# Layer-0 sample experts summed on the Vector engine, with the tile tags and the order of the layer-1 gate setup rearranged

A Trainium2 kernel in Tile, reviewed for correctness before it was run.

## The reference

~~~python
import jax, jax.numpy as jnp
from jax import lax
import numpy as np
D_MODEL = 1024
BATCH = 1
SEQ = 512
DEPTH = 2
DEC_BATCH = 8
DEC_SEQ = 16
PAST_LEN = 512
CHUNK = 64
N_EVEN = (DEPTH + 1) // 2
N_ODD = DEPTH // 2
RMS_EPS = 1e-6
CONV_DIM = D_MODEL // 2
CONV_WIDTH = 3
N_Q_HEADS = 8
N_KV_HEADS = 2
HEAD_DIM = 64
GQA_GROUP = N_Q_HEADS // N_KV_HEADS
ATTN_DIM = N_Q_HEADS * HEAD_DIM
KV_DIM = N_KV_HEADS * HEAD_DIM
WINDOW = 128
WINDOW_CHUNKS = WINDOW // CHUNK
BAND_KEYS = (WINDOW_CHUNKS + 1) * CHUNK
EVEN_SPLITS = [CONV_DIM, 2 * CONV_DIM, 3 * CONV_DIM, 3 * CONV_DIM + ATTN_DIM, 3 * CONV_DIM + ATTN_DIM + KV_DIM]
EVEN_IN_DIM = 3 * CONV_DIM + ATTN_DIM + 2 * KV_DIM
EVEN_MIX_DIM = CONV_DIM + ATTN_DIM
HGRN_EXPAND = 128
HGRN_HEADS = D_MODEL // HGRN_EXPAND
HGRN_DK = HGRN_EXPAND
HGRN_DV = D_MODEL // HGRN_HEADS
HGRN_BLOCK = 16
PEER_HEADS = 8
PEER_NKEYS = 128
PEER_N_EXPERTS = PEER_NKEYS * PEER_NKEYS
PEER_DKEY = 256
PEER_HALF = PEER_DKEY // 2
PEER_TOPK = 16
PEER_TOKEN_BLOCK = 128
kernel_name = 'hybrid_streaming_conv_swa_hgrn2_peer_step'
def rmsnorm(x, g):
    xf = x.astype(jnp.float32)
    y = xf * lax.rsqrt(jnp.mean(xf * xf, axis=-1, keepdims=True) + RMS_EPS)
    return (y * g.astype(jnp.float32)).astype(x.dtype)
def short_conv(u, buf, w):
    t = u.shape[1]
    up = jnp.concatenate([buf.astype(u.dtype), u], axis=1)
    y = w[0] * up[:, 0:t]
    for j in range(1, CONV_WIDTH):
        y = y + w[j] * up[:, j:j + t]
    return y, up[:, -(CONV_WIDTH - 1):]
def sink_attend(s, v, sinks, eq):
    sk = sinks.astype(jnp.float32).reshape(N_KV_HEADS, GQA_GROUP, 1, 1)
    m = jnp.maximum(jnp.max(s, axis=-1, keepdims=True), sk)
    p = jnp.exp(s - m)
    p = p / (jnp.sum(p, axis=-1, keepdims=True) + jnp.exp(sk - m))
    return jnp.einsum(eq, p.astype(v.dtype), v)
def swa_prompt(q, k, v, sinks):
    b, t = q.shape[:2]
    nc = t // CHUNK
    qc = q.reshape(b, nc, CHUNK, N_KV_HEADS, GQA_GROUP, HEAD_DIM)
    def band(z):
        zc = z.reshape(b, nc, CHUNK, N_KV_HEADS, HEAD_DIM)
        zp = jnp.pad(zc, ((0, 0), (WINDOW_CHUNKS, 0), (0, 0), (0, 0), (0, 0)))
        return jnp.concatenate([zp[:, j:j + nc] for j in range(WINDOW_CHUNKS + 1)], axis=2)
    kb, vb = band(k), band(v)
    key_chunk = jnp.arange(nc)[:, None] + (jnp.arange(BAND_KEYS) // CHUNK)[None, :] - WINDOW_CHUNKS
    valid = key_chunk >= 0
    s = jnp.einsum('bcqkgd,bcskd->bckgqs', qc, kb, preferred_element_type=jnp.float32) * (HEAD_DIM ** -0.5)
    s = jnp.where(valid[None, :, None, None, None, :], s, -jnp.inf)
    o = sink_attend(s, vb, sinks, 'bckgqs,bcskd->bcqkgd')
    return o.reshape(b, t, ATTN_DIM)
def swa_sample(q, k, v, k_cache, v_cache, sinks):
    b, t = q.shape[:2]
    kk = jnp.concatenate([k_cache.astype(k.dtype), k], axis=1)
    vv = jnp.concatenate([v_cache.astype(v.dtype), v], axis=1)
    qg = q.reshape(b, t, N_KV_HEADS, GQA_GROUP, HEAD_DIM)
    s = jnp.einsum('bqkgd,bskd->bkgqs', qg, kk, preferred_element_type=jnp.float32) * (HEAD_DIM ** -0.5)
    o = sink_attend(s, vv, sinks, 'bkgqs,bskd->bqkgd')
    return o.reshape(b, t, ATTN_DIM), kk[:, -WINDOW:], vv[:, -WINDOW:]
def even_mixer(xn, conv_buf, k_cache, v_cache, w_in, w_conv, q_gain, k_gain, sinks, w_out):
    b, t, _ = xn.shape
    z = xn @ w_in
    bg, cg, h, q, k, v = jnp.split(z, EVEN_SPLITS, axis=-1)
    conv_out, new_conv = short_conv(cg * h, conv_buf, w_conv)
    a_out = bg * conv_out
    q = rmsnorm(q.reshape(b, t, N_Q_HEADS, HEAD_DIM), q_gain)
    k = rmsnorm(k.reshape(b, t, N_KV_HEADS, HEAD_DIM), k_gain)
    v = v.reshape(b, t, N_KV_HEADS, HEAD_DIM)
    if k_cache is None:
        o = swa_prompt(q, k, v, sinks)
        new_k, new_v = k[:, -WINDOW:], v[:, -WINDOW:]
    else:
        o, new_k, new_v = swa_sample(q, k, v, k_cache, v_cache, sinks)
    mix = jnp.concatenate([a_out, o], axis=-1) @ w_out
    return mix, new_conv, new_k, new_v
def gla_blocks(q, k, v, logf, s0):
    b, t = q.shape[:2]
    L = HGRN_BLOCK
    n = -(-t // L)
    pad = n * L - t
    def blocks(z):
        zp = jnp.pad(z, ((0, 0), (0, pad), (0, 0), (0, 0)))
        return zp.reshape(b, n, L, z.shape[2], z.shape[3]).transpose(1, 0, 3, 2, 4)
    qb, kb, vb, fb = blocks(q), blocks(k), blocks(v), blocks(logf)
    causal = jnp.tril(jnp.ones((L, L), dtype=bool))
    def step(S, blk):
        qi, ki, vi, fi = blk
        cum = lax.cumsum(fi, axis=2)
        q_t = qi * jnp.exp(cum)
        k_t = ki * jnp.exp(-cum)
        A = jnp.where(causal, jnp.einsum('bhtd,bhsd->bhts', q_t, k_t), 0.0)
        o = jnp.einsum('bhts,bhse->bhte', A, vi) + jnp.einsum('bhtd,bhde->bhte', q_t, S)
        last = cum[:, :, -1:, :]
        S_new = jnp.exp(last[:, :, 0, :])[..., None] * S + jnp.einsum('bhsd,bhse->bhde', ki * jnp.exp(last - cum), vi)
        return S_new, o
    S, ob = lax.scan(step, s0, (qb, kb, vb, fb))
    o = ob.transpose(1, 0, 3, 2, 4).reshape(b, n * L, q.shape[2], v.shape[3])[:, :t]
    return o, S
def hgrn2_mixer(xn, state, w_in, lb_logits, layer, out_gain, w_out):
    b, t, _ = xn.shape
    z = xn @ w_in
    q, f, i, g = jnp.split(z, 4, axis=-1)
    lbs = jax.nn.softmax(lb_logits.astype(jnp.float32), axis=0)
    lbs = jnp.cumsum(lbs, axis=0) - lbs[0]
    lb = lbs[layer]
    fg = lb + (1.0 - lb) * jax.nn.sigmoid(f.astype(jnp.float32))
    logf = jnp.log(fg).reshape(b, t, HGRN_HEADS, HGRN_DK)
    kk = (1.0 - fg).reshape(b, t, HGRN_HEADS, HGRN_DK)
    qq = q.astype(jnp.float32).reshape(b, t, HGRN_HEADS, HGRN_DK)
    vv = i.astype(jnp.float32).reshape(b, t, HGRN_HEADS, HGRN_DV)
    o, S = gla_blocks(qq, kk, vv, logf, state.astype(jnp.float32))
    o = rmsnorm(o.reshape(b, t, D_MODEL).astype(xn.dtype), out_gain) * jax.nn.silu(g)
    return o @ w_out, S.astype(state.dtype)
def peer_ffn(xn, w_query, sub_keys, u_tab, v_tab):
    shape = xn.shape
    xf = xn.reshape(-1, D_MODEL)
    n = xf.shape[0]
    TB = PEER_TOKEN_BLOCK
    nb = -(-n // TB)
    xp = jnp.pad(xf, ((0, nb * TB - n), (0, 0))).reshape(nb, TB, D_MODEL)
    keys = sub_keys.astype(jnp.float32)
    def one_block(xb):
        q = (xb @ w_query).astype(jnp.float32).reshape(TB, PEER_HEADS, 2, PEER_HALF)
        s = jnp.einsum('thpd,hpkd->thpk', q, keys)
        sv, si = lax.top_k(s, PEER_TOPK)
        cand = sv[:, :, 0, :, None] + sv[:, :, 1, None, :]
        cand_idx = si[:, :, 0, :, None] * PEER_NKEYS + si[:, :, 1, None, :]
        cv, ci = lax.top_k(cand.reshape(TB, PEER_HEADS, PEER_TOPK * PEER_TOPK), PEER_TOPK)
        idx = jnp.take_along_axis(cand_idx.reshape(TB, PEER_HEADS, PEER_TOPK * PEER_TOPK), ci, axis=-1)
        gate = jax.nn.softmax(cv, axis=-1)
        u = jnp.take(u_tab, idx, axis=0)
        act = jax.nn.gelu(jnp.einsum('thkd,td->thk', u, xb).astype(jnp.float32), approximate=False)
        vr = jnp.take(v_tab, idx, axis=0)
        return jnp.einsum('thk,thkd->td', (gate * act).astype(xb.dtype), vr)
    y = lax.map(one_block, xp)
    return y.reshape(nb * TB, D_MODEL)[:n].reshape(shape)
def setup_inputs(seed: int = 0) -> dict:
    key = jax.random.key(seed)
    ks = jax.random.split(key, 22)
    f32 = jnp.float32
    def nrm(k, shape, scale):
        return scale * jax.random.normal(k, shape, f32)
    def gain(k, shape):
        return 1.0 + 0.01 * jax.random.normal(k, shape, f32)
    return {
        'x_prompt': nrm(ks[0], (BATCH, SEQ, D_MODEL), 1.0),
        'x_sample': nrm(ks[1], (DEC_BATCH, DEC_SEQ, D_MODEL), 1.0),
        'cache_conv': nrm(ks[2], (N_EVEN, DEC_BATCH, CONV_WIDTH - 1, CONV_DIM), 0.5),
        'cache_k': nrm(ks[3], (N_EVEN, DEC_BATCH, WINDOW, N_KV_HEADS, HEAD_DIM), 1.0),
        'cache_v': nrm(ks[4], (N_EVEN, DEC_BATCH, WINDOW, N_KV_HEADS, HEAD_DIM), 1.0),
        'state_hgrn': nrm(ks[5], (N_ODD, DEC_BATCH, HGRN_HEADS, HGRN_DK, HGRN_DV), 0.5),
        'norm_mix': gain(ks[6], (DEPTH, D_MODEL)),
        'norm_ffn': gain(ks[7], (DEPTH, D_MODEL)),
        'even_w_in': nrm(ks[8], (N_EVEN, D_MODEL, EVEN_IN_DIM), D_MODEL ** -0.5),
        'even_conv_w': nrm(ks[9], (N_EVEN, CONV_WIDTH, CONV_DIM), CONV_WIDTH ** -0.5),
        'even_q_gain': gain(ks[10], (N_EVEN, HEAD_DIM)),
        'even_k_gain': gain(ks[11], (N_EVEN, HEAD_DIM)),
        'even_sinks': nrm(ks[12], (N_EVEN, N_Q_HEADS), 0.5),
        'even_w_out': nrm(ks[13], (N_EVEN, EVEN_MIX_DIM, D_MODEL), EVEN_MIX_DIM ** -0.5),
        'hgrn_w_in': nrm(ks[14], (N_ODD, D_MODEL, 4 * D_MODEL), D_MODEL ** -0.5),
        'hgrn_lb': nrm(ks[15], (DEPTH, D_MODEL), 0.1),
        'hgrn_out_gain': gain(ks[16], (N_ODD, D_MODEL)),
        'hgrn_w_out': nrm(ks[17], (N_ODD, D_MODEL, D_MODEL), D_MODEL ** -0.5),
        'peer_w_query': nrm(ks[18], (DEPTH, D_MODEL, PEER_HEADS * PEER_DKEY), D_MODEL ** -0.5),
        'peer_sub_keys': nrm(ks[19], (DEPTH, PEER_HEADS, 2, PEER_NKEYS, PEER_HALF), PEER_HALF ** -0.5),
        'peer_u': nrm(ks[20], (DEPTH, PEER_N_EXPERTS, D_MODEL), D_MODEL ** -0.5),
        'peer_v': nrm(ks[21], (DEPTH, PEER_N_EXPERTS, D_MODEL), (PEER_HEADS * PEER_TOPK) ** -0.5),
    }
def reference(x_prompt, x_sample, cache_conv, cache_k, cache_v, state_hgrn, norm_mix, norm_ffn,
              even_w_in, even_conv_w, even_q_gain, even_k_gain, even_sinks, even_w_out,
              hgrn_w_in, hgrn_lb, hgrn_out_gain, hgrn_w_out,
              peer_w_query, peer_sub_keys, peer_u, peer_v):
    def run(x, conv_in, k_in, v_in, s_in):
        new_conv, new_k, new_v, new_s = [], [], [], []
        for l in range(DEPTH):
            j = l // 2
            xn = rmsnorm(x, norm_mix[l])
            if l % 2 == 0:
                mix, cb, kb, vb = even_mixer(
                    xn, conv_in[j], None if k_in is None else k_in[j], None if v_in is None else v_in[j],
                    even_w_in[j], even_conv_w[j], even_q_gain[j], even_k_gain[j], even_sinks[j], even_w_out[j])
                new_conv.append(cb)
                new_k.append(kb)
                new_v.append(vb)
            else:
                mix, sb = hgrn2_mixer(xn, s_in[j], hgrn_w_in[j], hgrn_lb, l, hgrn_out_gain[j], hgrn_w_out[j])
                new_s.append(sb)
            x = x + mix
            x = x + peer_ffn(rmsnorm(x, norm_ffn[l]), peer_w_query[l], peer_sub_keys[l], peer_u[l], peer_v[l])
        return x, jnp.stack(new_conv), jnp.stack(new_k), jnp.stack(new_v), jnp.stack(new_s)
    bp = x_prompt.shape[0]
    conv0 = jnp.zeros((N_EVEN, bp, CONV_WIDTH - 1, CONV_DIM), x_prompt.dtype)
    s0 = jnp.zeros((N_ODD, bp, HGRN_HEADS, HGRN_DK, HGRN_DV), x_prompt.dtype)
    y_prompt, conv_p, k_p, v_p, s_p = run(x_prompt, conv0, None, None, s0)
    y_sample, conv_s, k_s, v_s, s_s = run(x_sample, cache_conv, cache_k, cache_v, state_hgrn)
    return (y_prompt, y_sample, conv_p, k_p, v_p, s_p, conv_s, k_s, v_s, s_s)
_drawn_inputs = setup_inputs
def setup_inputs(seed=0):
    import zlib
    import numpy as np
    out = dict(_drawn_inputs(seed))
    spreads = {}
    factors = {'norm_mix': 3.361,
     'norm_ffn': 64.0,
     'even_q_gain': 38.638,
     'even_k_gain': 26.379,
     'even_sinks': 8.0,
     'hgrn_out_gain': 64.0}
    for name, (base, spread) in spreads.items():
        noise = np.random.default_rng([zlib.crc32(name.encode()), seed]).standard_normal(out[name].shape)
        drawn = base * np.exp(spread * noise) if base else spread * noise
        out[name] = __import__('jax').numpy.asarray(drawn.astype(out[name].dtype))
    for name, factor in factors.items():
        out[name] = (out[name] * factor).astype(out[name].dtype)
    return out
~~~

## The kernel before

This version passed the check below.

Parts that the change does not touch are left out, as marked.

~~~python
from contextlib import ExitStack
import concourse.bass as bass
import concourse.tile as tile
from concourse import mybir
from concourse._compat import with_exitstack
from concourse.masks import make_identity
F32 = mybir.dt.float32
F32R = mybir.dt.float32r
I32 = mybir.dt.int32
U32 = mybir.dt.uint32
U16 = mybir.dt.uint16
AF = mybir.ActivationFunctionType
OP = mybir.AluOpType
AX = mybir.AxisListType
EPS = 1e-6
NEG = -1e30
LOW = -3e38
NG = 6
NZ = 3
PACE = ((4,4,4,0)*10+(4,)*90,(3,))
THR = (1, 1, 1)
GM, GR, GS = ((4,),(1,)*40+(2,)*60), (8,8), (8,8)
KT = (1, 0)
LATER = 1000
ORDER = ('SSPSPSPSPSPPPPPPPPSPSPPPSPSPSPSS','SPPP'*50)
K0, SN = 56, (1,)
PS = 1000
SW2 = [('g', 'g', 'g')]
SB2 = ['s']
SW1, S1T = ('u4', 'uh', 'xa'), ('lay', 'lays', 'lay')
SHARE = (3, 3)
FR = (0, 1)
MK = 1
WB = dict(p=['y0','y1'],r=['y2','y3','s','y5'],o=['y4'])
KB = (0, 40)
LD = (1000, 0)
PO = (0, 1)
PEO = (0, 1)
LG = 4
DEEP = (54, 126)
LW = (1000, 1000)
RS = 0
SUM = dict(s=(None, "xn"), t=("vm", "vm"))
KQ = (-1, -1)
SC = (0, 1)
FE = ((12, 5, 72), (12, 8, 82))
class Group:
    def __init__(self, name, x, c0, n, tiles):
        self.name, self.x, self.c0, self.n, self.tiles = name, x, c0, n, tiles
    def xk(self, k):
        return self.x[:, k, self.c0:self.c0 + self.n]
@with_exitstack
def kernel_body(ctx: ExitStack, tc: tile.TileContext, t: dict):
    nc = tc.nc
    V, S, P, T, Y = nc.vector, nc.scalar, nc.gpsimd, nc.tensor, nc.sync
    con = ctx.enter_context(tc.tile_pool(name="con", bufs=1))
    sb = ctx.enter_context(tc.tile_pool(name="sb", bufs=1))
    ps = ctx.enter_context(tc.tile_pool(name="ps", bufs=1, space=bass.MemoryType.PSUM))
    dr = ctx.enter_context(tc.tile_pool(name="dr", bufs=1, space=bass.MemoryType.DRAM))
    BUFS = {"u4": 2, "uh": 2, "lo": 2, "v4": 4, "vh": 2, "w3": 2, "ge": 2, "g8": 2,
            "nat": 2, "g": NG, "sq": 2, "at": 2, "ai": 5, "vm": 1, "bt": 2, "bi": 2, "el": 2, "els": 2, "ln": 1,
            "gatea": 2, "mr": 1, "xa": 2, "xb": 4}
    def tl(tag, shape, dt=F32, name=None):
        return sb.tile(shape, dt, name=name or tag, tag=tag, bufs=BUFS.get(tag, 1))
    banks, turn = {}, {}
    def bank(tag):
        return ps.tile([128, 512], F32, name="p" + tag, tag=tag, bufs=1)
    def gps(who):
        turn[who] = turn.get(who, -1) + 1
        return bank(banks[who][turn[who] % len(banks[who])])
    cons = con.tile([128, 78], F32, name="cons")
    Y.dma_start(cons, t["cons"])
    gain = [cons[:, 8 * i:8 * i + 8] for i in range(4)]
    convw = cons[:, 32:44].rearrange("p (j c) -> p j c", c=4)
# ... lines 75 to 77 left out
    xs = con.tile([128, 8, 128], F32, name="xs")
    Y.dma_start(xs, t["xT"][:, :, 512:640])
    xp = con.tile([128, 8, 512], F32, name="xp")
    Y.dma_start(xp, t["xT"][:, :, 0:512])
    GP = Group("p", xp, 0, 512, [(128 * i, "p", i) for i in range(4)])
    GS_ = Group("s", xs, 0, 128, [(0, "s", 0)])
    GT = Group("t", xp, 0, 128, [(0, "p", 0)])
    GA = Group("a", xp, 128, 384, [(128 * i, "p", i + 1) for i in range(3)])
    ident = con.tile([128, 128], F32, name="ident")
    make_identity(nc, ident)
    identr = con.tile([128, 128], F32R, name="identr")
    V.tensor_copy(identr, ident)
    ones = con.tile([128, 128], F32, name="ones")
    V.memset(ones, 1.0)
    ones2 = con.tile([128, 128], F32, name="ones2")
# ... lines 93 to 95 left out
    iota = con.tile([128, 128], F32, name="iota")
    P.iota(iota, pattern=[[1, 128]], base=0, channel_multiplier=0, allow_small_or_imprecise_dtypes=True)
    iota16 = iota[:, 0:16]
    qgain8 = con.tile([128, 1], F32, name="qgain8")
    V.tensor_scalar(qgain8, cons[:, 44:45], 0.125, None, op0=OP.mult)
    kgain = cons[:, 45:46]
    blk = con.tile([128, 128], F32, name="blk")
# ... lines 103 to 108 left out
    trib = con.tile([128, 128], F32, name="trib")
    P.affine_select(trib, blk, pattern=[[1, 128]], compare_op=OP.is_ge, fill=0.0,
                    base=0, channel_multiplier=-1)
    pblk = con.tile([128, 8], F32, name="pblk")
    V.tensor_reduce(pblk, bview, axis=AX.X, op=OP.add)
    V.tensor_scalar(pblk, pblk, 1.0 / 16, None, op0=OP.mult)
    par = con.tile([128, 2], F32, name="par")
    V.tensor_reduce(par, pblk.rearrange("p (g e) -> p e g", e=2), axis=AX.X, op=OP.add)
    scanm = con.tile([128, 512], F32, name="scanm")
    V.memset(scanm, 1.0)
    V.memset(scanm[:, 0:512:16], 0.0)
    lbt = con.tile([128, 6, 8], F32, name="lbt")
# ... lines 121 to 127 left out
    V.tensor_tensor(lbt[:, 2], lbt[:, 2], lbt[:, 3], op=OP.mult)
    V.tensor_tensor(lbt[:, 4], lbt[:, 1], lbt[:, 2], op=OP.add)
    V.tensor_tensor(lbt[:, 4], lbt[:, 4], lbt[:, 1], op=OP.subtract)
    V.tensor_scalar(lbt[:, 5], lbt[:, 4], -1.0, 1.0, op0=OP.mult, op1=OP.add)
    lb, oml = lbt[:, 4], lbt[:, 5]
    place = con.tile([128, 2], F32, name="place")
    P.iota(place[:, 0:1], pattern=[[1, 1]], base=0, channel_multiplier=1, allow_small_or_imprecise_dtypes=True)
    for g in range(3):
        V.tensor_scalar(place[:, 1:2], place[:, 0:1], g * (32.0 * 128 * 128) + 32, 32.0 * 128 * 128 - 32,
                        op0=OP.is_ge, op1=OP.mult)
        V.tensor_tensor(place[:, 0:1], place[:, 0:1], place[:, 1:2], op=OP.add)
    gz = dr.tile([4, 128, 128, 32], F32, name="gz", tag="gz", bufs=1)
    zero = con.tile([128, 256], F32, name="zero")
    stone = con.tile([1, 1], F32, name="stone")
    fills = []
    def cleared():
        while mark[0] is None:
            yield 1
        after(V.memset(zero, 0.0))
        flat = gz.rearrange("g p k t -> (g p k t)").rearrange("(p r c) -> p r c", p=128, c=256)
        for i in range(0, 64, 16):
            fills.append(Y.dma_start(flat[:, i:i + 16], zero[:, None].to_broadcast([128, 16, 256])))
            for _ in range(6):
                yield 1
    def behind(ins, others):
        for d in others:
            tc.add_manual_dep(ins.ins, d.ins.name, mybir.DependencyInfo(
                mybir.DependencyClass.Sync, mybir.DependencyReason.DATA), reason="gates in DRAM")
    zring = []
    for i in range(NZ):
        z = con.tile([128, 2, 63], F32, name=f"zr{i}")
        V.memset(z, 0.0)
        zring.append(z)
    lay = tl("lay", [128, 1536])
    lays = tl("lays", [128, 512])
    kTz = {"p": [lay[:, 512 * g:512 * g + 512] for g in range(2)], "s": [lays[:, 128 * g:128 * g + 128] for g in range(2)]}
    vnat = {"p": lay[:, 1024:1536].rearrange("p (s d) -> p s d", s=4), "s": lays[:, None, 256:384]}
    mask_s = lays[:, 384:512]
    for z in kTz.values():
        V.memset(z[0][64:128], 0.0)
        V.memset(z[1][0:64], 0.0)
    V.tensor_scalar(mask_s, blk, 1.0, -NEG, op0=OP.subtract, op1=OP.mult)
    Y.dma_start(t["o_ks"][:, 0:112, :], t["ck"][:, 16:128, :])
    Y.dma_start(t["o_vs"][:, 0:112, :], t["cv"][:, 16:128, :])
    marks = []
    def follow(ins, m):
        tc.add_manual_dep(ins.ins, m.ins.name, mybir.DependencyInfo(
            mybir.DependencyClass.NoSync, mybir.DependencyReason.SCHED_ONLY), reason="order")
    tg = {"s": dict(w=[('g', 'uh', 'lo')], sq="g", r="g", v="g", a="g", x="g"),
          "p": dict(w=("u4", "uh", "lo"), sq="sq", r="pa", v="pb", a="w3", x="ge")}
    def small(tag, n, name=None):
        return tl(tag, [128, 512 if n > 128 or tag != "idf" else 128], name=name)[:, :n]
    def rsqrt(who, src, n, inv, out):
        vn = small(tg[who]["v"], n, "rs_v")
# ... lines 182 to 192 left out
    def split(hi, lo, src):
        S.activation(hi, src, AF.Copy)
        return V.tensor_tensor(lo, src, hi.bitcast(F32), op=OP.subtract)
    def xhl_tile(G):
        if G is GP:
            w = [tl(tag, [128, 2, 512], F32R, name="xhl") for tag in ("xa", "xa", "xb", "xb", "xb", "xb", "xc", "xd")]
            return lambda v, k: w[k][:, v]
        w = [tl("nat", [128, 8, 128], F32R, name=f"xhl{v}") for v in range(2)]
        return lambda v, k: w[v][:, k]
    def rmsnorm(G, gi):
        n = G.n
        p = gps(G.name)
        for k in range(8):
            sq = small(tg[G.name]["sq"], n, "sq")
# ... lines 207 to 211 left out
        for k in range(8):
            xn = small(tg[G.name]["sq"], n, "xn")
            V.scalar_tensor_tensor(xn, G.xk(k), gain[gi][:, k:k + 1], r, op0=OP.mult, op1=OP.mult)
            split(xhl(0, k), xhl(1, k), xn)
# ... lines 216 to 512 left out
    def hgrn(G, gs):
# ... lines 514 to 555 left out
        def masked(vi):
# ... lines 557 to 559 left out
            return vm
        def update(j, cur, nxt, kd, vm, el):
            for r in range(4):
                kv = gps(who)
# ... lines 564 to 675 left out
        yield from out_proj(G, hl, t["wo1"], r)
    def best(sv, si, w):
        V.max(out=sv[:, 0:8], in_=w)
        V.max_index(out=si[:, 0:8], in_max=sv[:, 0:8], in_values=w)
# ... lines 680 to 682 left out
        V.max_index(out=si[:, 8:16], in_max=sv[:, 8:16], in_values=m)
    def route_p(l, xhl, sv, si):
        for hp in range(16):
            if hp % 8 == 0:
# ... lines 687 to 695 left out
            yield 1
    def route_s(l, xhl, sv, si, kt_tag):
        for m in range(4):
            if m % 2 == 0:
                kt = tl(kt_tag, [128, 8, 128], name="keys")
                Y.dma_start(kt, t["keys"][l, :, 4 * m:4 * m + 8])
            q = small(tg["s"]["x"], 512, "qq")
            S.activation(q, linear4(xhl, t["wq"][l, 4 * m:4 * m + 4]).rearrange("p b c -> p (b c)"), AF.Copy)
            s = gps("s")
            for a in range(4):
                T.matmul(s[:, 128 * a:128 * a + 128], q[:, 128 * a:128 * a + 128], kt[:, (4 * m + a) % 8],
                         start=True, stop=True)
            for a in range(4):
                best(sv[:, 4 * m + a], si[:, 4 * m + a], s[:, 128 * a:128 * a + 128])
            yield 1
    def select(name, sv, si, quad):
        cv = tl("cv", [128, 8, 16])
        ci = tl("ci", [128, 8, 16], U32)
        kf = tl("pb", [128, 2, 8, 16], name="kf")
        s5 = sv.rearrange("p (h s) k -> p h s k", s=2)
        i5 = si.rearrange("p (h s) k -> p h s k", s=2)
        cand = tl(quad, [128, 8, 112], name="cand")
        V.tensor_tensor(cand[:, :, 0:64].rearrange("p h (i j) -> p h i j", i=4),
                        s5[:, :, 0, 0:4, None].to_broadcast([128, 8, 4, 16]),
                        s5[:, :, 1, None, :].to_broadcast([128, 8, 4, 16]), op=OP.add)
        V.tensor_tensor(cand[:, :, 64:112].rearrange("p h (i j) -> p h i j", i=12),
                        s5[:, :, 0, 4:16, None].to_broadcast([128, 8, 12, 4]),
                        s5[:, :, 1, None, 0:4].to_broadcast([128, 8, 12, 4]), op=OP.add)
        for g in range(8):
            best(cv[:, g], ci[:, g], cand[:, g])
# ... lines 726 to 734 left out
        for side in range(2):
            for hh in range(2):
                hs = slice(4 * hh, 4 * hh + 4)
                oh = tl(quad, [128, 64, 16], name="oh")
                V.tensor_tensor(oh, iu[:, side, 64 * hh:64 * hh + 64, None].to_broadcast([128, 64, 16]),
                                iota16[:, None, :].to_broadcast([128, 64, 16]), op=OP.is_equal)
                o4 = oh.rearrange("p (h k) i -> p h k i", h=4)
                V.tensor_tensor(o4, o4, i5[:, hs, side, None, :].to_broadcast([128, 4, 16, 16]), op=OP.mult)
                V.tensor_reduce(kf[:, side, hs].rearrange("p h k -> p (h k)"), oh, axis=AX.X, op=OP.add)
        gate = tl("gate" + name, [128, 8, 16])
        V.tensor_tensor(gate, cv, cv[:, :, 0:1].to_broadcast([128, 8, 16]), op=OP.subtract)
        S.activation(gate, gate, AF.Exp)
        gsum = tl("gsum", [128, 8])
        V.tensor_reduce(gsum, gate, axis=AX.X, op=OP.add)
        V.reciprocal(gsum, gsum)
        V.tensor_tensor(gate, gate, gsum[:, :, None].to_broadcast([128, 8, 16]), op=OP.mult)
        k2 = kf.rearrange("p s h k -> p s (h k)")
        return k2[:, 0], k2[:, 1], gate.rearrange("p h k -> p (h k)")
    def sparse_peer(G, l, xhl, sv, si, quad, acc=None):
        who = G.name
        xn = tl("xn", [128, 1024], name="xnn")
        for hf in range(2):
            p = gps(who)
            for u in range(4):
                for v in range(2):
                    T.matmul(p[:, 128 * u:128 * u + 128], xhl(v, 4 * hf + u), identr, start=(v == 0), stop=(v == 1))
            S.activation(xn[:, 512 * hf:512 * hf + 512], p, AF.Copy)
        k1, k2, gate = select(who, sv, si, quad)
        idf = tl("idf", [128, 128])
        V.scalar_tensor_tensor(idf, k1, 128.0, k2, op0=OP.mult, op1=OP.add)
        idt = None
        if acc is None:
            tp = gps(who)[:, :128]
            T.transpose(tp, idf, ident)
            idt = tl("bt", [128, 128], I32, name="idt")
            V.tensor_copy(idt, tp)
        yield 1
        idx = tl("bi", [128, 128], I32, name="idx")
        after(V.tensor_copy(idx, idf))
        w = tl("wact", [128, 128])
        rows = []
        for s in range(128 + LG):
            if s < 128:
                rows.append(tl("g", [128, 1024], name="gu"))
                P.indirect_dma_start(out=rows[s], out_offset=None, in_=t["u"][l],
                                     in_offset=bass.IndirectOffsetOnAxis(ap=idx[:, s:s + 1], axis=0))
            if s >= LG:
                g = rows[s - LG]
                d = V.tensor_tensor_reduce(out=g, in0=g, in1=xn, scale=1.0, scalar=0.0, op0=OP.mult, op1=OP.add,
                                           accum_out=w[:, s - LG:s - LG + 1])
                if paced[0] == 2:
                    after(d, 4 - s % 4)
                elif s % 4 == 0 and paced[0]:
                    after(d)
            yield 1
        S.activation(w, w, AF.Gelu)
        V.tensor_tensor(w, w, gate, op=OP.mult)
        if acc is not None:
            yield from weighted(G, l, idx, w, acc)
        else:
            yield from multiplied(G, l, idt, w)
    def put(G, l, hf, t0, n, q):
        xv = G.x[:, 4 * hf:4 * hf + 4, G.c0 + t0:G.c0 + t0 + n]
        V.tensor_tensor(xv, xv, q, op=OP.add)
        if l and t0 + n == 128:
            o0 = 512 if G is GS_ else G.c0
            Y.dma_start(t["o_y"][:, 4 * hf:4 * hf + 4, o0:o0 + 128], G.x[:, 4 * hf:4 * hf + 4, G.c0:G.c0 + 128])
    def weighted(G, l, idx, w, acc):
        y = tl(acc, [128, 1024], name="yv")
        rows = []
        for s in range(128 + LG):
            if s < 128:
                rows.append(tl("g", [128, 1024], name="gv"))
                P.indirect_dma_start(out=rows[s], out_offset=None, in_=t["v"][l],
                                     in_offset=bass.IndirectOffsetOnAxis(ap=idx[:, s:s + 1], axis=0))
            if s >= LG:
                e = s - LG
                if e == 0:
                    d = V.tensor_scalar(y, rows[e], w[:, e:e + 1], None, op0=OP.mult)
                else:
                    d = V.scalar_tensor_tensor(y, rows[e], w[:, e:e + 1], y, op0=OP.mult, op1=OP.add)
                if paced[0] == 2:
                    after(d, 4 - s % 4)
                elif s % 4 == 0 and paced[0]:
                    after(d)
            yield 1
        for hf in range(2):
            q = gps("v").rearrange("p (k q) -> p k q", k=4)
            for u in range(4):
                T.transpose(q[:, u], y[:, 512 * hf + 128 * u:512 * hf + 128 * u + 128], ident)
            put(G, l, hf, 0, 128, q)
    def multiplied(G, l, idt, w):
        tp = gps("v")[:, :128]
        T.transpose(tp, w, ident)
        wT = tl("wT", [128, 4, 32])
        S.activation(wT.rearrange("p c j -> p (c j)"), tp, AF.Copy)
        tok = [64 * rd + 32 * c + j for rd in range(2) for j in range(32) for c in range(2)]
        rows = []
        for s in range(128 + LG):
            if s < 128:
                rows.append(tl("g", [128, 1024], name="gv"))
                P.indirect_dma_start(out=rows[s], out_offset=None, in_=t["v"][l],
                                     in_offset=bass.IndirectOffsetOnAxis(ap=idt[:, tok[s]:tok[s] + 1], axis=0))
            yield 1
            if s < LG:
                continue
            i, c = tok[s - LG], (s - LG) % 2
            rd, j = i // 64, i % 32
            if c == 0:
                if j == 0:
                    y = gps("v")
                z = zring[j % NZ]
                d = V.tensor_copy(z[:, :, 31:32], wT[:, 2 * rd:2 * rd + 2, j:j + 1])
                if paced[0] == 2:
                    after(d, 4 - 2 * (j % 2))
                elif j % 2 == 0 and paced[0]:
                    after(d)
            for hf in range(2):
                q0 = 64 * hf + 32 * c
                T.matmul(y[q0:q0 + 32], z[:, c, 31 - j:63 - j], rows[s - LG][:, 512 * hf:512 * hf + 512], start=(j == 0),
                         stop=(j == 31), skip_group_check=True, tile_position=(0, q0))
            if j < 31 or c == 0:
                continue
            ys = tl("ln", [128, 512], name="ys")
            S.activation(ys, y, AF.Copy)
            q = gps("v").rearrange("p (k q) -> p k q", k=4)
            for u in range(4):
                T.transpose(q[:, u], ys[:, 128 * u:128 * u + 128], ident)
            for hf in range(2):
                put(G, l, hf, 64 * rd, 64, q[:, :, 64 * hf:64 * hf + 64])
    def dense_peer(l, xhl, sv, si):
        G = GA
        n = G.n
        FIRST, EACH, NA = FE[l]
        AHEAD = list(range(128 - NA, 128))
        nt = len(G.tiles)
        gd = dr.tile([n // 32, 128, 128, 32], F32, name="gd", tag="gd", bufs=1)
        sd = dr.tile([len(AHEAD), 128, n], F32, name="sd", tag="sd", bufs=1)
        early = iter(AHEAD)
        def ahead(m):
            for _ in range(m):
                k = next(early, None)
                if k is None:
                    return
                w = halves(("u4", "uh", "lo"), [128, 8, 128], t["uT"][l, k])
                i = AHEAD.index(k)
                s = gps("h")[:, :n]
                product(s, w, xhl)
                ge = small("ge", n)
                S.activation(ge, s, AF.Gelu)
                Y.dma_start(sd[i], ge)
        def found(a, k1, k2, gate):
            tr = []
            for v, sc in ((k1, 1.0), (k2, 1.0), (gate, 1.0), (k1, -1.0), (gate, -2.0)):
                if sc > 0:
                    tp = gps("a")[:, :128]
                    T.transpose(tp, v, ident)
                d = tl("ai", [128, 128], name="tr")
                S.activation(d, tp if sc > 0 else tr[0 if v is k1 else 2], AF.Copy, scale=sc)
                tr.append(d)
            k1T, k2T, gT, nk1, ng = tr
            if FR[l]:
                gh = tl("sq", [128, 512], F32R, name="gh")
                split(gh[:, 0:128], ng, gT)
            for q in range(4):
                st = [tl("g8", [128, 64, 32], name=f"st{i}") for i in range(2)]
                for q2 in range(4):
                    t0 = 32 * q + 8 * q2
                    oh = tl("vm" if FR[l] else "vh", [128, 8, 128], name="ohb")
                    V.tensor_tensor(oh, iota[:, None, :].to_broadcast([128, 8, 128]),
                                    k2T[:, t0:t0 + 8, None].to_broadcast([128, 8, 128]), op=OP.is_equal)
                    if FR[l]:
                        e1 = tl("nat", [128, 8, 128], F32R, name="e1")
                        V.tensor_tensor(e1, iota[:, None, :].to_broadcast([128, 8, 128]),
                                        k1T[:, t0:t0 + 8, None].to_broadcast([128, 8, 128]), op=OP.is_equal)
                        ohh = tl("vh", [128, 8, 128], F32R, name="ohh")
                        V.tensor_tensor(ohh, oh, gh[:, t0:t0 + 8, None].bitcast(F32).to_broadcast([128, 8, 128]), op=OP.mult)
                    for t4 in range(2):
                        p = gps("a").rearrange("p (t k) -> p t k", t=4)
                        ats = tl("at", [128, 4, 128], F32R if FR[l] else F32, name="oha")
                        for u in range(4):
                            tt = t0 + 4 * t4 + u
                            at = ats[:, u]
                            if FR[l]:
                                o = 4 * t4 + u
                                S.activation(at, oh[:, o], AF.Copy, scale=ng[:, tt:tt + 1])
                                T.matmul(p[:, u], ohh[:, o], e1[:, o], start=True, stop=False)
                                T.matmul(p[:, u], at, e1[:, o], start=False, stop=True)
                                continue
                            if u % SHARE[l] == SHARE[l] - 1:
                                S.activation(at, iota, AF.Abs, bias=nk1[:, tt:tt + 1])
                                S.activation(at, at, AF.Relu, bias=gT[:, tt:tt + 1], scale=ng[:, tt:tt + 1])
                            else:
                                V.tensor_scalar(at, iota, k1T[:, tt:tt + 1], gT[:, tt:tt + 1],
                                                op0=OP.is_equal, op1=OP.mult)
                            T.matmul(p[:, u], oh[:, 4 * t4 + u], at, start=True, stop=True)
                        o0 = 8 * q2 + 4 * t4
                        for i in range(2):
                            S.activation(st[i][:, :, o0:o0 + 4].rearrange("p k t -> p t k"),
                                         p[:, :, 64 * i:64 * i + 64], AF.Copy)
                for i in range(2):
                    Y.dma_start(gd[4 * a + q, :, 64 * i:64 * i + 64, :], st[i])
                yield 1
        def spread(k1, k2, gate):
            at = tl("ai", [128, 128], name="at0")
            V.scalar_tensor_tensor(at, k2, 128.0, k1, op0=OP.mult, op1=OP.add)
            V.tensor_scalar(at, at, 32.0, place[:, 0:1], op0=OP.mult, op1=OP.add)
            ati = tl("ai", [128, 128], I32, name="ati")
            V.tensor_copy(ati, at)
            flat = gz.rearrange("g p k (t o) -> (g p k t) o", o=1)
            last = fills
            for h in range(9):
                f = P.memset(stone, 0.0)
                behind(f, last)
                if fences:
                    follow(f, fences[-1])
                fences.append(f)
                last = []
                for j in range(16 * h, min(16 * h + 16, 128)):
                    d = P.indirect_dma_start(out=flat, out_offset=bass.IndirectOffsetOnAxis(ap=ati[:, j:j + 1], axis=0),
                                             in_=gate[:, j:j + 1], in_offset=None, compute_op=OP.add)
                    tc.declare_no_dep(d.ins, group="gz", reason="other elements")
                    tc.add_to_no_dep_group("gz", d.ins)
                    follow(d, f)
                    last.append(d)
        fences = []
        for _ in range(FIRST):
            ahead(1)
            yield 1
        if SC[l]:
            spread(*select("a", sv[:, 0], si[:, 0], "v4"))
        for a in range(SC[l], nt):
            for _ in found(a, *select("a", sv[:, a], si[:, a], "v4")):
                ahead(EACH)
                yield 1
        ahead(len(AHEAD))
        yp = [[bank(f"y{2 * a + hf}") for hf in range(2)] for a in range(nt)]
        gch = {}
        mult = [None, None]
        def scores(k):
# ... lines 975 to 978 left out
            else:
                w = halves(("u4", "uh", "lo"), [128, 8, 128], t["uT"][l, k])
                s = bank("b" if k < KB[l] and k % 2 else "s")[:, :n]
                product2(s, w, xhl, mult[1] if PEO[l] else None) if PO[l] else product(s, w, xhl)
                S.activation(ge, s, AF.Gelu)
            if k % 4 == 0:
                gch[k // 4] = tl("g8", [128, n // 32, 4, 32], name="gch")
                if SC[l]:
                    behind(Y.dma_start(gch[k // 4][:, 0:4], gz[:, :, k:k + 4, :].rearrange("g p k t -> p g k t")), fences[-1:])
                g0 = 4 * SC[l]
                Y.dma_start(gch[k // 4][:, g0:], gd[g0:, :, k:k + 4, :].rearrange("g p k t -> p g k t"))
            g3 = ge.rearrange("p (g t) -> p g t", t=32)
            marks.append(None)
            marks[-1] = mult[0] = V.tensor_tensor(g3, g3, gch[k // 4][:, :, k % 4], op=OP.mult)
            wt = tl(("w3", "nat")[k % 2] if deep else "w3", [128, 2, 384], F32R, name="wt")[:, :, :n]
            marks.append(split(wt[:, 0], wt[:, 1], ge))
            return wt
        def values(k):
            return halves(("v4", "vh", "lo"), [128, 1024], t["v"][l][128 * k:128 * k + 128])
        def combine(k, wt, vh):
            for wv, vv in ((0, 0), (1, 0), (0, 1)):
                for a in range(nt):
                    for hf in range(2):
                        mult[1] = T.matmul(yp[a][hf], wt[:, wv, 128 * a:128 * a + 128], vh[vv][:, 512 * hf:512 * hf + 512],
                                 start=(k == 0 and wv == 0 and vv == 0), stop=(k == 127 and vv == 1))
        todo = iter(range(128))
        wts, vhs = {}, {}
        for k in range(128):
            while len(wts) <= (2 if DEEP[l] > k + 2 else 1):
                j = next(todo, None)
                if j is None:
                    break
                wts[j] = scores(j)
                if DEEP[l] <= j + 1 and j not in vhs:
                    vhs[j] = values(j)
            for j in (k, k + 1):
                if j < 128 and j not in vhs:
                    vhs[j] = values(j)
            combine(k, wts.pop(k), vhs[k])
            mark[0] = mult[0]
            yield 1
        for a, (c0, kind, i) in enumerate(G.tiles):
            for hf in range(2):
                ys = tl("vh", [128, 512], name="ys")
                S.activation(ys, yp[a][hf], AF.Copy)
                q = bank(f"y{2 * a + hf}").rearrange("p (k q) -> p k q", k=4)
                for u in range(4):
                    T.transpose(q[:, u], ys[:, 128 * u:128 * u + 128], ident)
                xv = G.x[:, 4 * hf:4 * hf + 4, G.c0 + c0:G.c0 + c0 + 128]
                V.tensor_tensor(xv, xv, q, op=OP.add)
                if l:
                    Y.dma_start(t["o_y"][:, 4 * hf:4 * hf + 4, G.c0 + c0:G.c0 + c0 + 128], xv)
    mark, paced = [None], [False]
    def after(ins, back=0):
        m = marks[-back] if back and len(marks) >= back else mark[0]
        if m is not None:
            tc.add_manual_dep(ins.ins, m.ins.name, mybir.DependencyInfo(
                mybir.DependencyClass.NoSync, mybir.DependencyReason.SCHED_ONLY), reason="order")
    gathers, late, later = [], [], [LATER]
    def gather(n):
        for _ in range(n):
            at = tc.cur_priority
            tc.cur_priority = at + later[0]
            while gathers:
                try:
                    next(gathers[0])
                    break
                except StopIteration:
                    gathers.pop(0)
            tc.cur_priority = at
    def chain_s(l):
        if l == 0:
            yield from even_s(None)
        else:
            yield from hgrn(GS_, tl("xc", [128, 8, 128], name="gss"))
        xhl = rmsnorm(GS_, 1 + 2 * l)
        tags = S1T if l else ("g", "g", "g")
        top = tl(tags[1], [128, 384], name="tops")
        sv = top[:, 0:256].rearrange("p (h k) -> p h k", k=16)
        si = top[:, 256:384].bitcast(U16).rearrange("p (h k) -> p h k", k=16)
        yield from route_s(l, xhl, sv, si, tags[0])
        sp = sparse_peer(GS_, l, xhl, sv, si, tags[2], SUM["s"][l])
        next(sp)
        gathers.append(sp)
        yield 1
    def mixer_p(l):
        if l == 0:
            mixt = [tl("v4", [128, 2, 512], name=f"mix{i}") for i in range(4)]
            yield from even_p(mixt)
        else:
            yield from hgrn(GP, GsP([tl("v4", [128, 2, 512], name=f"gs{i}") for i in range(4)]))
    class GsP:
        def __init__(self, w):
# ... lines 1072 to 1076 left out
    for l in range(2):
# ... lines 1078 to 1080 left out
        order = iter(ORDER[l])
        clears = cleared() if SC[l] else iter(())
        mp = mixer_p(l)
        mk, mark[0], paced[0] = 0, None, THR[0]
        later[0] = LW[l]
        while True:
            w = next(order, "P")
            next(clears, None)
            if w == "S":
                if cs is not None:
                    next(cs, None)
                continue
            if next(mp, None) is None:
                break
            if gathers:
                gather(GM[l][mk % len(GM[l])])
                mk += 1
                if l and mk == PS:
                    banks["p"] = ["y0", "y1", "s"]
        for _ in clears:
            pass
        for _ in cs or ():
            pass
        paced[0] = False
        later[0] = LATER
        xhl = rmsnorm(GP, 1 + 2 * l)
        banks.update({"p": ["y0", "y1", "y2", "y3"], "a": ["y0", "y1", "y2", "y3"], "h": ["s", "y5"]})
        sv, si = tl("v4", [128, 4, 16, 16], name="sv"), tl("w3", [128, 4, 16, 16], U16, name="si")
        xa = lambda v, k, xhl=xhl: xhl(v, k)[:, 128:512]
        xt = lambda v, k, xhl=xhl: xhl(v, k)[:, 0:128]
        de = dense_peer(l, xa, sv[:, 1:4], si[:, 1:4])
        for i, _ in enumerate(route_p(l, xhl, sv, si)):
            if i < FE[l][0]:
                next(de)
            gather(GR[l])
        spt = sparse_peer(GT, l, xt, sv[:, 0], si[:, 0], "v4", SUM["t"][l])
        next(spt)
        if KT[l] < 0:
            gathers.append(spt)
        for i in range(12 - 4 * SC[l]):
            next(de)
            if i == KQ[l]:
                gathers.append(spt)
            gather(GS[l])
        mark[0], paced[0] = None, THR[1 + l]
        marks.clear()
        later[0] = LD[l]
        if l == 0:
            banks.update({"s": ["s"], "u": ['b']})
            tg["s"] = dict(w=[SW1], sq="sq", r="pa", v="pb", a="idf", x="pa")
            cs = chain_s(1)
        for k, _ in enumerate(de):
            if k == KT[l]:
                gathers.append(spt)
            if l or gathers and (gathers[0] is spt or cs is not None):
                gather(PACE[l][k % len(PACE[l])])
            if l == 0 and cs is not None and k >= K0:
                if spt not in gathers:
                    tg["s"]["w"] = SW2
                    banks["s"] = SB2
                    if late and next(late[0], None) is None:
                        late.pop(0)
                for _ in range(SN[k % len(SN)]):
                    if cs is not None and next(cs, None) is None:
                        cs = None
        if l == 0:
            while late:
                for _ in late.pop(0):
                    pass
            for _ in cs or ():
                pass
            cs = None
        paced[0] = False
        later[0] = LATER
        while gathers and (l or gathers[0] is spt):
            gather(1)
def kernel(**inputs):
    import numpy as np
    import concourse.bacc as bacc
    from concourse.bass_utils import run_bass_kernel_spmd
    a = {k: np.asarray(v) for k, v in inputs.items()}
    C = np.ascontiguousarray
# ... lines 1163 to 1173 left out
    cons = np.concatenate(
        [col(a["norm_mix"][0]), col(a["norm_ffn"][0]), col(a["norm_mix"][1]), col(a["norm_ffn"][1]),
         a["even_conv_w"][0].reshape(3, 4, 128).transpose(2, 0, 1).reshape(128, 12),
         np.tile(a["even_q_gain"][0], 2)[:, None], np.tile(a["even_k_gain"][0], 2)[:, None],
# ... lines 1178 to 1205 left out
    for k, v in ins.items():
        t[k] = nc.dram_tensor(k, v.shape, mybir.dt.from_np(v.dtype), kind="ExternalInput").ap()
    for k, s in outs.items():
        t[k] = nc.dram_tensor(k, s, F32, kind="ExternalOutput").ap()
# ... lines 1210 to 1228 left out
~~~

## The change

The value side of the sparse expert layer now always accumulates gathered rows on the Vector engine in `weighted`, so the TensorE path `multiplied` and its `zring` tiles go away. The layer-0 sample group accumulates in tag "vm", and a flag `held` keeps that accumulation from starting while the prompt's routing is being emitted. In layer 1 the gate scatter is issued before the first prompt tile's selection, with its tiles on tags "idf" and "bt". More scores are computed ahead (94), and ScalarE takes half of the one-hot tiles in layer 0.

~~~diff
--- before.py
+++ after.py
@@ -15,9 +15,8 @@
 EPS = 1e-6
 NEG = -1e30
 LOW = -3e38
 NG = 6
-NZ = 3
 PACE = ((4,4,4,0)*10+(4,)*90,(3,))
 THR = (1, 1, 1)
 GM, GR, GS = ((4,),(1,)*40+(2,)*60), (8,8), (8,8)
 KT = (1, 0)
@@ -27,9 +26,9 @@
 PS = 1000
 SW2 = [('g', 'g', 'g')]
 SB2 = ['s']
 SW1, S1T = ('u4', 'uh', 'xa'), ('lay', 'lays', 'lay')
-SHARE = (3, 3)
+SHARE = (2, 2)
 FR = (0, 1)
 MK = 1
 WB = dict(p=['y0','y1'],r=['y2','y3','s','y5'],o=['y4'])
 KB = (0, 40)
@@ -39,12 +38,12 @@
 LG = 4
 DEEP = (54, 126)
 LW = (1000, 1000)
 RS = 0
-SUM = dict(s=(None, "xn"), t=("vm", "vm"))
+SUM = dict(s=("vm", "xn"), t=("vm", "vm"))
 KQ = (-1, -1)
 SC = (0, 1)
-FE = ((12, 5, 72), (12, 8, 82))
+FE = ((12, 5, 72), (12, 10, 94))
 class Group:
     def __init__(self, name, x, c0, n, tiles):
         self.name, self.x, self.c0, self.n, self.tiles = name, x, c0, n, tiles
     def xk(self, k):
@@ -58,9 +57,9 @@
     ps = ctx.enter_context(tc.tile_pool(name="ps", bufs=1, space=bass.MemoryType.PSUM))
     dr = ctx.enter_context(tc.tile_pool(name="dr", bufs=1, space=bass.MemoryType.DRAM))
     BUFS = {"u4": 2, "uh": 2, "lo": 2, "v4": 4, "vh": 2, "w3": 2, "ge": 2, "g8": 2,
             "nat": 2, "g": NG, "sq": 2, "at": 2, "ai": 5, "vm": 1, "bt": 2, "bi": 2, "el": 2, "els": 2, "ln": 1,
-            "gatea": 2, "mr": 1, "xa": 2, "xb": 4}
+            "gatea": 3, "mr": 1, "xa": 2, "xb": 4}
     def tl(tag, shape, dt=F32, name=None):
         return sb.tile(shape, dt, name=name or tag, tag=tag, bufs=BUFS.get(tag, 1))
     banks, turn = {}, {}
     def bank(tag):
@@ -136,29 +135,24 @@
         V.tensor_scalar(place[:, 1:2], place[:, 0:1], g * (32.0 * 128 * 128) + 32, 32.0 * 128 * 128 - 32,
                         op0=OP.is_ge, op1=OP.mult)
         V.tensor_tensor(place[:, 0:1], place[:, 0:1], place[:, 1:2], op=OP.add)
     gz = dr.tile([4, 128, 128, 32], F32, name="gz", tag="gz", bufs=1)
-    zero = con.tile([128, 256], F32, name="zero")
+    zero = con.tile([128, 128], F32, name="zero")
     stone = con.tile([1, 1], F32, name="stone")
     fills = []
     def cleared():
         while mark[0] is None:
             yield 1
         after(V.memset(zero, 0.0))
-        flat = gz.rearrange("g p k t -> (g p k t)").rearrange("(p r c) -> p r c", p=128, c=256)
-        for i in range(0, 64, 16):
-            fills.append(Y.dma_start(flat[:, i:i + 16], zero[:, None].to_broadcast([128, 16, 256])))
+        flat = gz.rearrange("g p k t -> (g p k t)").rearrange("(p r c) -> p r c", p=128, c=128)
+        for i in range(0, 128, 32):
+            fills.append(Y.dma_start(flat[:, i:i + 32], zero[:, None].to_broadcast([128, 32, 128])))
             for _ in range(6):
                 yield 1
     def behind(ins, others):
         for d in others:
             tc.add_manual_dep(ins.ins, d.ins.name, mybir.DependencyInfo(
                 mybir.DependencyClass.Sync, mybir.DependencyReason.DATA), reason="gates in DRAM")
-    zring = []
-    for i in range(NZ):
-        z = con.tile([128, 2, 63], F32, name=f"zr{i}")
-        V.memset(z, 0.0)
-        zring.append(z)
     lay = tl("lay", [128, 1536])
     lays = tl("lays", [128, 512])
     kTz = {"p": [lay[:, 512 * g:512 * g + 512] for g in range(2)], "s": [lays[:, 128 * g:128 * g + 128] for g in range(2)]}
     vnat = {"p": lay[:, 1024:1536].rearrange("p (s d) -> p s d", s=4), "s": lays[:, None, 256:384]}
@@ -749,9 +743,9 @@
         V.reciprocal(gsum, gsum)
         V.tensor_tensor(gate, gate, gsum[:, :, None].to_broadcast([128, 8, 16]), op=OP.mult)
         k2 = kf.rearrange("p s h k -> p s (h k)")
         return k2[:, 0], k2[:, 1], gate.rearrange("p h k -> p (h k)")
-    def sparse_peer(G, l, xhl, sv, si, quad, acc=None):
+    def sparse_peer(G, l, xhl, sv, si, quad, acc):
         who = G.name
         xn = tl("xn", [128, 1024], name="xnn")
         for hf in range(2):
             p = gps(who)
@@ -761,14 +755,8 @@
             S.activation(xn[:, 512 * hf:512 * hf + 512], p, AF.Copy)
         k1, k2, gate = select(who, sv, si, quad)
         idf = tl("idf", [128, 128])
         V.scalar_tensor_tensor(idf, k1, 128.0, k2, op0=OP.mult, op1=OP.add)
-        idt = None
-        if acc is None:
-            tp = gps(who)[:, :128]
-            T.transpose(tp, idf, ident)
-            idt = tl("bt", [128, 128], I32, name="idt")
-            V.tensor_copy(idt, tp)
         yield 1
         idx = tl("bi", [128, 128], I32, name="idx")
         after(V.tensor_copy(idx, idf))
         w = tl("wact", [128, 128])
@@ -788,12 +776,11 @@
                     after(d)
             yield 1
         S.activation(w, w, AF.Gelu)
         V.tensor_tensor(w, w, gate, op=OP.mult)
-        if acc is not None:
-            yield from weighted(G, l, idx, w, acc)
-        else:
-            yield from multiplied(G, l, idt, w)
+        while held[0]:
+            yield 0
+        yield from weighted(G, l, idx, w, acc)
     def put(G, l, hf, t0, n, q):
         xv = G.x[:, 4 * hf:4 * hf + 4, G.c0 + t0:G.c0 + t0 + n]
         V.tensor_tensor(xv, xv, q, op=OP.add)
         if l and t0 + n == 128:
@@ -822,47 +809,8 @@
             q = gps("v").rearrange("p (k q) -> p k q", k=4)
             for u in range(4):
                 T.transpose(q[:, u], y[:, 512 * hf + 128 * u:512 * hf + 128 * u + 128], ident)
             put(G, l, hf, 0, 128, q)
-    def multiplied(G, l, idt, w):
-        tp = gps("v")[:, :128]
-        T.transpose(tp, w, ident)
-        wT = tl("wT", [128, 4, 32])
-        S.activation(wT.rearrange("p c j -> p (c j)"), tp, AF.Copy)
-        tok = [64 * rd + 32 * c + j for rd in range(2) for j in range(32) for c in range(2)]
-        rows = []
-        for s in range(128 + LG):
-            if s < 128:
-                rows.append(tl("g", [128, 1024], name="gv"))
-                P.indirect_dma_start(out=rows[s], out_offset=None, in_=t["v"][l],
-                                     in_offset=bass.IndirectOffsetOnAxis(ap=idt[:, tok[s]:tok[s] + 1], axis=0))
-            yield 1
-            if s < LG:
-                continue
-            i, c = tok[s - LG], (s - LG) % 2
-            rd, j = i // 64, i % 32
-            if c == 0:
-                if j == 0:
-                    y = gps("v")
-                z = zring[j % NZ]
-                d = V.tensor_copy(z[:, :, 31:32], wT[:, 2 * rd:2 * rd + 2, j:j + 1])
-                if paced[0] == 2:
-                    after(d, 4 - 2 * (j % 2))
-                elif j % 2 == 0 and paced[0]:
-                    after(d)
-            for hf in range(2):
-                q0 = 64 * hf + 32 * c
-                T.matmul(y[q0:q0 + 32], z[:, c, 31 - j:63 - j], rows[s - LG][:, 512 * hf:512 * hf + 512], start=(j == 0),
-                         stop=(j == 31), skip_group_check=True, tile_position=(0, q0))
-            if j < 31 or c == 0:
-                continue
-            ys = tl("ln", [128, 512], name="ys")
-            S.activation(ys, y, AF.Copy)
-            q = gps("v").rearrange("p (k q) -> p k q", k=4)
-            for u in range(4):
-                T.transpose(q[:, u], ys[:, 128 * u:128 * u + 128], ident)
-            for hf in range(2):
-                put(G, l, hf, 64 * rd, 64, q[:, :, 64 * hf:64 * hf + 64])
     def dense_peer(l, xhl, sv, si):
         G = GA
         n = G.n
         FIRST, EACH, NA = FE[l]
@@ -935,12 +883,12 @@
                 for i in range(2):
                     Y.dma_start(gd[4 * a + q, :, 64 * i:64 * i + 64, :], st[i])
                 yield 1
         def spread(k1, k2, gate):
-            at = tl("ai", [128, 128], name="at0")
+            at = tl("idf", [128, 128], name="at0")
             V.scalar_tensor_tensor(at, k2, 128.0, k1, op0=OP.mult, op1=OP.add)
             V.tensor_scalar(at, at, 32.0, place[:, 0:1], op0=OP.mult, op1=OP.add)
-            ati = tl("ai", [128, 128], I32, name="ati")
+            ati = tl("bt", [128, 128], I32, name="ati")
             V.tensor_copy(ati, at)
             flat = gz.rearrange("g p k (t o) -> (g p k t) o", o=1)
             last = fills
             for h in range(9):
@@ -1033,9 +981,9 @@
         m = marks[-back] if back and len(marks) >= back else mark[0]
         if m is not None:
             tc.add_manual_dep(ins.ins, m.ins.name, mybir.DependencyInfo(
                 mybir.DependencyClass.NoSync, mybir.DependencyReason.SCHED_ONLY), reason="order")
-    gathers, late, later = [], [], [LATER]
+    gathers, late, later, held = [], [], [LATER], [False]
     def gather(n):
         for _ in range(n):
             at = tc.cur_priority
             tc.cur_priority = at + later[0]
@@ -1108,17 +1056,22 @@
         sv, si = tl("v4", [128, 4, 16, 16], name="sv"), tl("w3", [128, 4, 16, 16], U16, name="si")
         xa = lambda v, k, xhl=xhl: xhl(v, k)[:, 128:512]
         xt = lambda v, k, xhl=xhl: xhl(v, k)[:, 0:128]
         de = dense_peer(l, xa, sv[:, 1:4], si[:, 1:4])
+        held[0] = l == 0
         for i, _ in enumerate(route_p(l, xhl, sv, si)):
             if i < FE[l][0]:
                 next(de)
             gather(GR[l])
+        held[0] = False
+        if SC[l]:
+            next(de)
+            gather(GS[l])
         spt = sparse_peer(GT, l, xt, sv[:, 0], si[:, 0], "v4", SUM["t"][l])
         next(spt)
         if KT[l] < 0:
             gathers.append(spt)
-        for i in range(12 - 4 * SC[l]):
+        for i in range(12 - 5 * SC[l]):
             next(de)
             if i == KQ[l]:
                 gathers.append(spt)
             gather(GS[l])
~~~

## The check

The check is the build for the chip, then a run in the instruction-level simulator with its race detector on. The run must end, and the outputs must be finite and agree with the reference within bounds. The ways it can end:

A. it passes
B. a data race: two accesses to the same memory (SBUF, PSUM or DRAM) that nothing orders, a PSUM bank conflict among them
C. a semaphore race: a wait that different increments can meet, or an increment or clear that is not ordered with a wait and can change what the wait sees
D. deadlock or hang: instructions wait on each other for ever, whether the build finds the cycle, the simulator stops, or the run times out
E. NaN or inf turns up in an output or on the way
F. wrong values: finite, but they differ from the reference by more than the check allows
G. a read of memory that was never written or still holds another tile's data, or an access out of bounds
H. the build refuses the kernel: no space, an operand or instruction that the hardware rules do not allow, or a check of the builder such as low-precision accumulation
I. the chip stops the program with an error

## The review, before the run

**Tag "vm" (one slot), layer 0.** This is the main new sharing. `sp` writes `y = tl(acc, [128, 1024])` and reads it in the closing transposes. `spt` then takes "vm" for its own `y`.
- `gather` advances only `gathers[0]`, so `spt`'s `weighted` is emitted after all of `sp`. First writes and releases come in the same order.
- `found` in layer 0 uses "vh" because `FR[0]` is 0.
- If the hidden part of `route_p` uses "vm", `while held[0]: yield 0` keeps a `weighted` that has not started out of that window. `held[0] = False` follows the loop, so no later drain can spin.

**Step counts, layer 0.** The u loop gives 132 yields and `weighted` another 132.
- If the u loop ends during routing, the twelve `gather(8)` calls give 96 steps and about 36 are left.
- `PACE` gives 12 steps per four trips, so `sp` ends near k = 12. If nothing ran in the mixer, about 40 are left and it ends near k = 13.
- `chain_s(1)` reads `xs` from `K0 = 56`, after `put` has been emitted.
- `spt` ends near k = 85, where it would have ended near 77 before.

**Later end of `spt`.** In the dense loop `late` runs only when `spt not in gathers`, so it now starts later.
- The layer-0 scores from k = 56 on come from `sd` (NA = 72). After that the dense loop no longer needs xhl, "u4", "uh" or bank "s", so `chain_s(1)` cannot block it through those.
- What `late` holds is in lines not shown. If it pins a slot that later `cs` steps rewrite, the delay could close a slot cycle. This place deserves the least trust.

**Other long-lived tiles.**
- `w` ("wact", one slot) now lives through `weighted`. `spt` writes its own only after `sp` is exhausted.
- `idx` ("bi", two slots) serves `sp` and `spt`, and `sp`'s is free by k ≈ 13.
- "xn" in layer 0 is free after the u loop, as before. In layer 1 the added `gather` before `spt` only helps.
- The final `q = gps("v")` is the call `spt` already made inside the dense loop, so its banks cope with that moment.

**Layer-1 order.** Twelve `next(de)` calls in routing cover `FIRST`. `found` yields four times for each of two tiles, so 8 are needed. The new code makes 1 + (12 - 5) = 8. For layer 0 it makes 12 for three tiles.

`at` ("idf") is read by the copy to `ati` before `spt` writes its `idf`. `sp`'s `idf` was consumed at its first gather step. `ati` moves to "bt", whose visible user `idt` is gone. "gatea" with three slots holds one scatter gate and two `found` gates. `kf` is consumed before the next `select`.

**Zero fill.** 4·128·128·32 / 128 = 16384 floats per partition, which is 128 rows of 128. Four transfers of 32 rows cover it, and `fills` still has four entries for `behind`. The skill's DMA page allows a repeated source.

**Ahead scores.** 12 + 8·10 = 92, and `ahead(len(AHEAD))` adds the last two of 94. `sd` is sized from `len(AHEAD)`.

**Space.** `zring`, `wT` and half of `zero` go, and one 512-byte "gatea" slot is added, so SBUF use falls.

**Numerics and layout.** With `SHARE` 2, odd `u` computes Relu(g - 2g·|d|): g at d = 0 and zero for |d| ≥ 1. This fits the func(scale·in + bias) form on the skill's ScalarE page. `weighted` keeps tokens on partitions with `idx[:, s]`, and its transposes match the existing `put(G, l, hf, 0, 128, q)`. The sum stays fp32.

**Leftovers.** No visible line still names `NZ`, `zring`, `multiplied` or `idt`, and every `sparse_peer` call passes `acc`.

Chances: A 74%, B 3%, C 1%, D 13%, E 1%, F 3%, G 2%, H 2%, I 1%.
Forecast: A

## The result

The version passed the check. It also gave the right result on a Trainium2 chip.

## Which parts matter

Each of these was run through the same check:

- the change without its part at lines 19 to 31 (from `NZ = 3`) of the kernel before: passed the check

## Why

The run with the part from `NZ = 3` to `SHARE` left out also passed. The check therefore passes with `SHARE` at 3 or at 2, and with an unused `NZ` or none. The other parts were run only together, so the traces below carry the explanation.

**Tag "vm" in layer 0.** `sp` and `spt` each take `y = tl(acc, [128, 1024], name="yv")` on the one slot. `gather` advances only `gathers[0]`, so all of `sp` is emitted, its transposes and `put` included, before `spt` reaches its own `y`. `found` stays off the tag, because `"vm" if FR[l] else "vh"` gives "vh" for layer 0.

**The flag `held`.** It is true only around the routing loop, and `held[0] = False` follows at once. A generator that arrives early yields 0 and emits nothing. If that reset were missing, `sp` would stay at the head of `gathers` through the layer-0 dense loop. Its `put` into `xs` would then be emitted after `chain_s(1)`, which starts at `K0 = 56`, had read `xs`. The result could be finite wrong values, unless a slot cycle stopped the build first, since `spt` would also be stuck holding "idf" (not run).

With the reset in place, at most about 40 of `sp`'s steps remain for the dense loop. `PACE` gives 12 per four trips, so `sp` ends near k = 13, far ahead of 56.

**Tag "idf" in layer 1.** `at` moved from "ai" (five slots) to "idf" (one slot). This is safe because `spread` now comes first: the added `if SC[l]: next(de)` stands before `spt = sparse_peer(...)`. In code order `at` is written, then copied to `ati`, and only then does `spt` write its `idf`.

With the old order and the new tag, `spt`'s `idf` would be the holder and be written first. `at` would be the waiter and come second. The read that releases `idf`, `after(V.tensor_copy(idx, idf))`, would come third, in the dense loop (`KT[1]` is 0).

That copy is placed behind `mark[0]`, the latest gate multiply. The multiply reads `gch[0]`, whose load from `gz` waits on `fences[-1:]`. The last fence waits for the scatters, which read `ati` and so need `at`. The chain closes, and the build or the run would deadlock (not run).

**Yield counts.** `FIRST` takes 12 `next(de)` calls in routing. The next call runs `spread` and goes on into `found` for the second tile. Two tiles at four yields make 8, which equals 1 + (12 - 5). One call more would start the dense loop before `mark`, `marks`, `paced` and `later` are set for it.

**Gates in DRAM.** Four fills of 32 rows by 128 floats cover the 16384 floats per partition. `for _ in clears: pass` finishes them in code order before `spread` takes `last = fills`, so the first fence waits for all four.

**Scores ahead.** 12 + 8·10 + 2 = 94, and `sd` is sized from `len(AHEAD)`.

**Not settled.** The evidence does not show whether `held` is needed, whether "gatea" needs its third slot, or what `late` would have met had `spt` ended later still. No run left those parts out.

## On a chip

The version also gave the right result on a Trainium2 chip, which covers the accumulating scatters into `gz` for that run. The Trainium skill's page on DMA says that an accumulate can lose a write that lands on the same bytes in between; the code relies on distinct elements within a batch and on the `stone` fences, and one right run does not cover every timing. Speed is not shown by anything here.

## The review in hindsight

The forecast was right. The deciding steps were the emission order through `gathers[0]`, the release of `held` straight after routing, and the count 1 + (12 - 5) = 8.

There is one real gap. The review closed the "idf" move in two sentences, by noting that `at` is read before `spt` writes `idf` and that `sp`'s `idf` was consumed earlier. It did not say what that order prevents: the cycle through `after`, the gate multiply, `gch`, the fences and `ati`. That is a hard constraint on the order in the visible change. Instead it gave least trust to the later end of `spt` against `late`, which depends on lines not shown and proved harmless.

## What to carry to other kernels

When a tile moves to a tag with one slot, list every other tile of that tag in code order and find the accesses that the release of each one waits for. Then follow the added ordering edges of those accesses as well as their data: an order-only edge such as `after` can lead back to the waiter. When a generator is reordered or held back, count its yields against every caller, and check that the flag is cleared before anything needs its output.
